# Row maxima and softmax shift of the paged decode attention

A Trainium2 kernel in raw Bass, reviewed for correctness before it was run.

## The reference

~~~python
import math
import jax, jax.numpy as jnp
from jax import lax
import numpy as np
D_MODEL = 1024
BATCH = 1
SEQ = 512
DEPTH = 1
DEC_BATCH = 8
DEC_SEQ = 4
PAST_LEN = 2048
PAGE_SIZE = 128
D_MIX = D_MODEL
D_HGRN = D_MIX // 2
H_HGRN = 4
DK_HGRN = D_HGRN // H_HGRN
DV_HGRN = D_HGRN // H_HGRN
D_FOX = D_MIX - D_HGRN
H_FOX = 8
DH_FOX = D_FOX // H_FOX
D_FF = 2816
CHUNK_HGRN = 64
Q_BLOCK = 128
EPS = 1e-6
TINY = 1e-30
NEG = -1e30
D_IN = 4 * D_HGRN + 3 * D_FOX + H_FOX
kernel_name = 'hymba_hgrn2_fox_macaron_step'
def rmsnorm(x, g):
    xf = x.astype(jnp.float32)
    y = xf * lax.rsqrt(jnp.mean(xf * xf, axis=-1, keepdims=True) + EPS)
    return (y * g.astype(jnp.float32)).astype(x.dtype)
def headnorm(o, gain):
    h, d = o.shape[-2], o.shape[-1]
    y = o * lax.rsqrt(jnp.mean(o * o, axis=-1, keepdims=True) + EPS)
    y = y * gain.astype(jnp.float32).reshape(h, d)
    return y.reshape(o.shape[:-2] + (h * d,))
def swiglu(h, w_in, w_out):
    a, b = jnp.split(h @ w_in, 2, axis=-1)
    return (jax.nn.silu(a) * b) @ w_out
def hgrn_lower_bounds(lb_param):
    p = jax.nn.softmax(lb_param.astype(jnp.float32), axis=0)
    return jnp.cumsum(p, axis=0) - p[0]
def hgrn2(a_q, a_f, a_i, a_g, lb, gain, state0):
    bn, t_len, _ = a_q.shape
    f32 = jnp.float32
    f_gate = lb + (1.0 - lb) * jax.nn.sigmoid(a_f.astype(f32))
    logf = jnp.log(jnp.maximum(f_gate, TINY))
    k = 1.0 - f_gate
    q = a_q.astype(f32)
    v = a_i.astype(f32)
    c = math.gcd(t_len, CHUNK_HGRN)
    n = t_len // c
    def chunks(a):
        return a.reshape(bn, n, c, H_HGRN, a.shape[-1] // H_HGRN).transpose(1, 0, 3, 2, 4)
    qc, kc, lfc, vc = chunks(q), chunks(k), chunks(logf), chunks(v)
    causal = jnp.tril(jnp.ones((c, c), dtype=bool))[:, :, None]
    def step(s_prev, inp):
        qb, kb, lfb, vb = inp
        a_cum = jnp.cumsum(lfb, axis=2)
        diff = a_cum[:, :, :, None, :] - a_cum[:, :, None, :, :]
        decay = jnp.where(causal, jnp.exp(jnp.where(causal, diff, 0.0)), 0.0)
        scores = jnp.einsum('bhtd,bhsd,bhtsd->bhts', qb, kb, decay)
        o = jnp.einsum('bhts,bhsv->bhtv', scores, vb) + jnp.einsum('bhtd,bhdv->bhtv', qb * jnp.exp(a_cum), s_prev)
        a_last = a_cum[:, :, -1:, :]
        s_new = jnp.exp(a_last[:, :, 0, :])[..., None] * s_prev + jnp.einsum('bhsd,bhsv->bhdv', kb * jnp.exp(a_last - a_cum), vb)
        return s_new, o
    s_fin, oc = lax.scan(step, state0.astype(f32), (qc, kc, lfc, vc))
    o = oc.transpose(1, 0, 3, 2, 4).reshape(bn, t_len, H_HGRN, DV_HGRN)
    o = headnorm(o, gain) * jax.nn.silu(a_g.astype(f32))
    return o.astype(a_q.dtype), s_fin.astype(state0.dtype)
def fox_prompt(q, k, v, logf):
    bn, t_len = q.shape[0], q.shape[1]
    f32 = jnp.float32
    scale = DH_FOX ** -0.5
    qf, kf, vf = q.astype(f32) * scale, k.astype(f32), v.astype(f32)
    cum = jnp.cumsum(logf, axis=1).transpose(0, 2, 1)
    nb = t_len // Q_BLOCK
    qb = qf.reshape(bn, nb, Q_BLOCK, H_FOX, DH_FOX).transpose(1, 0, 2, 3, 4)
    cb = cum.reshape(bn, H_FOX, nb, Q_BLOCK).transpose(2, 0, 1, 3)
    pos_q = jnp.arange(t_len).reshape(nb, Q_BLOCK)
    pos_k = jnp.arange(t_len)
    def block(args):
        qi, ci, pq = args
        s = jnp.einsum('bqhd,bkhd->bhqk', qi, kf) + ci[..., None] - cum[:, :, None, :]
        s = jnp.where(pq[:, None] >= pos_k[None, :], s, NEG)
        p = jax.nn.softmax(s, axis=-1)
        return jnp.einsum('bhqk,bkhd->bqhd', p, vf)
    o = lax.map(block, (qb, cb, pos_q))
    return o.transpose(1, 0, 2, 3, 4).reshape(bn, t_len, H_FOX, DH_FOX)
def fox_decode(q, k, v, logf, k_past, v_past, logf_past):
    f32 = jnp.float32
    t_len = q.shape[1]
    p_len = k_past.shape[1]
    scale = DH_FOX ** -0.5
    qf = q.astype(f32) * scale
    lfp = logf_past.astype(f32)
    suffix = (lax.cumsum(lfp, axis=1, reverse=True) - lfp).transpose(0, 2, 1)
    cq = jnp.cumsum(logf, axis=1).transpose(0, 2, 1)
    s_past = jnp.einsum('bqhd,bkhd->bhqk', qf, k_past.astype(f32)) + cq[..., None] + suffix[:, :, None, :]
    s_new = jnp.einsum('bqhd,bkhd->bhqk', qf, k.astype(f32)) + cq[..., :, None] - cq[..., None, :]
    causal = jnp.tril(jnp.ones((t_len, t_len), dtype=bool))
    s_new = jnp.where(causal, s_new, NEG)
    p = jax.nn.softmax(jnp.concatenate([s_past, s_new], axis=-1), axis=-1)
    o = jnp.einsum('bhqk,bkhd->bqhd', p[..., :p_len], v_past.astype(f32))
    return o + jnp.einsum('bhqk,bkhd->bqhd', p[..., p_len:], v.astype(f32))
def token_mix(h, w_in, f_bias, lb, hgrn_gain, fox_gain, w_out, state0, attend):
    bn, t_len, _ = h.shape
    p = h @ w_in
    cuts = [D_HGRN, 2 * D_HGRN, 3 * D_HGRN, 4 * D_HGRN, 4 * D_HGRN + D_FOX, 4 * D_HGRN + 2 * D_FOX, 4 * D_HGRN + 3 * D_FOX]
    a_q, a_f, a_i, a_g, f_q, f_k, f_v, f_f = jnp.split(p, cuts, axis=-1)
    o_a, s_fin = hgrn2(a_q, a_f, a_i, a_g, lb, hgrn_gain, state0)
    q = f_q.reshape(bn, t_len, H_FOX, DH_FOX)
    k = f_k.reshape(bn, t_len, H_FOX, DH_FOX)
    v = f_v.reshape(bn, t_len, H_FOX, DH_FOX)
    logf = jax.nn.log_sigmoid(f_f.astype(jnp.float32) + f_bias.astype(jnp.float32))
    o_f = headnorm(attend(q, k, v, logf), fox_gain).astype(h.dtype)
    out = jnp.concatenate([o_a, o_f], axis=-1) @ w_out
    return out, k, v, logf, s_fin
def setup_inputs(seed: int = 0) -> dict:
    key = jax.random.key(seed)
    ks = jax.random.split(key, 24)
    n_pages = PAST_LEN // PAGE_SIZE
    n_used = DEC_BATCH * n_pages
    n_pool = n_used + max(1, n_used // 4)
    nrm = jax.random.normal
    f32 = jnp.float32
    page_table = jax.random.permutation(ks[0], n_pool)[:n_used].reshape(DEC_BATCH, n_pages).astype(jnp.int32)
    return {
        'x_prompt': nrm(ks[1], (BATCH, SEQ, D_MODEL), f32),
        'x_sample': nrm(ks[2], (DEC_BATCH, DEC_SEQ, D_MODEL), f32),
        'cache_k': nrm(ks[3], (DEPTH, n_pool, PAGE_SIZE, H_FOX, DH_FOX), f32),
        'cache_v': nrm(ks[4], (DEPTH, n_pool, PAGE_SIZE, H_FOX, DH_FOX), f32),
        'cache_logf': jax.nn.log_sigmoid(3.0 + nrm(ks[5], (DEPTH, n_pool, PAGE_SIZE, H_FOX), f32)),
        'state_hgrn': 0.5 * nrm(ks[6], (DEPTH, DEC_BATCH, H_HGRN, DK_HGRN, DV_HGRN), f32),
        'page_table': page_table,
        'norm_ffn1': 1.0 + 0.02 * nrm(ks[7], (DEPTH, D_MODEL), f32),
        'ffn1_w_in': nrm(ks[8], (DEPTH, D_MODEL, 2 * D_FF), f32) * D_MODEL ** -0.5,
        'ffn1_w_out': nrm(ks[9], (DEPTH, D_FF, D_MODEL), f32) * D_FF ** -0.5,
        'norm_mix': 1.0 + 0.02 * nrm(ks[10], (DEPTH, D_MODEL), f32),
        'w_in_mix': nrm(ks[11], (DEPTH, D_MODEL, D_IN), f32) * D_MODEL ** -0.5,
        'hgrn_lb': nrm(ks[12], (DEPTH, D_HGRN), f32),
        'fox_f_bias': 3.0 + 0.5 * nrm(ks[13], (DEPTH, H_FOX), f32),
        'hgrn_out_gain': 1.0 + 0.02 * nrm(ks[14], (DEPTH, D_HGRN), f32),
        'fox_out_gain': 1.0 + 0.02 * nrm(ks[15], (DEPTH, D_FOX), f32),
        'w_out_mix': nrm(ks[16], (DEPTH, D_MIX, D_MODEL), f32) * D_MIX ** -0.5,
        'norm_ffn2': 1.0 + 0.02 * nrm(ks[17], (DEPTH, D_MODEL), f32),
        'ffn2_w_in': nrm(ks[18], (DEPTH, D_MODEL, 2 * D_FF), f32) * D_MODEL ** -0.5,
        'ffn2_w_out': nrm(ks[19], (DEPTH, D_FF, D_MODEL), f32) * D_FF ** -0.5,
        'norm_final': 1.0 + 0.02 * nrm(ks[20], (D_MODEL,), f32),
    }
def reference(x_prompt, x_sample, cache_k, cache_v, cache_logf, state_hgrn, page_table,
              norm_ffn1, ffn1_w_in, ffn1_w_out, norm_mix, w_in_mix, hgrn_lb, fox_f_bias,
              hgrn_out_gain, fox_out_gain, w_out_mix, norm_ffn2, ffn2_w_in, ffn2_w_out, norm_final):
    lbs = hgrn_lower_bounds(hgrn_lb)
    db = x_sample.shape[0]
    def sample_attend(l):
        k_past = cache_k[l, page_table].reshape(db, -1, H_FOX, DH_FOX)
        v_past = cache_v[l, page_table].reshape(db, -1, H_FOX, DH_FOX)
        lf_past = cache_logf[l, page_table].reshape(db, -1, H_FOX)
        return lambda q, k, v, lf: fox_decode(q, k, v, lf, k_past, v_past, lf_past)
    def run(x, state0_of, attend_of):
        ks, vs, lfs, ss = [], [], [], []
        for l in range(DEPTH):
            x = x + 0.5 * swiglu(rmsnorm(x, norm_ffn1[l]), ffn1_w_in[l], ffn1_w_out[l])
            m, k, v, lf, s_fin = token_mix(rmsnorm(x, norm_mix[l]), w_in_mix[l], fox_f_bias[l], lbs[l],
                                           hgrn_out_gain[l], fox_out_gain[l], w_out_mix[l],
                                           state0_of(l), attend_of(l))
            x = x + m
            x = x + 0.5 * swiglu(rmsnorm(x, norm_ffn2[l]), ffn2_w_in[l], ffn2_w_out[l])
            ks.append(k)
            vs.append(v)
            lfs.append(lf)
            ss.append(s_fin)
        return rmsnorm(x, norm_final), jnp.stack(ks), jnp.stack(vs), jnp.stack(lfs), jnp.stack(ss)
    zero_state = jnp.zeros((x_prompt.shape[0], H_HGRN, DK_HGRN, DV_HGRN), state_hgrn.dtype)
    y_prompt, new_k_prompt, new_v_prompt, new_logf_prompt, new_hgrn_prompt = run(
        x_prompt, lambda l: zero_state, lambda l: fox_prompt)
    y_sample, new_k_sample, new_v_sample, new_logf_sample, new_hgrn_sample = run(
        x_sample, lambda l: state_hgrn[l], sample_attend)
    return (y_prompt, y_sample, new_k_prompt, new_v_prompt, new_logf_prompt, new_hgrn_prompt,
            new_k_sample, new_v_sample, new_logf_sample, new_hgrn_sample)
_drawn_inputs = setup_inputs
def setup_inputs(seed=0):
    import zlib
    import numpy as np
    out = dict(_drawn_inputs(seed))
    spreads = {}
    factors = {'norm_ffn1': 4.959,
     'hgrn_out_gain': 8.0,
     'fox_out_gain': 5.144,
     'norm_ffn2': 8.0,
     'norm_final': 2.963}
    for name, (base, spread) in spreads.items():
        noise = np.random.default_rng([zlib.crc32(name.encode()), seed]).standard_normal(out[name].shape)
        drawn = base * np.exp(spread * noise) if base else spread * noise
        out[name] = __import__('jax').numpy.asarray(drawn.astype(out[name].dtype))
    for name, factor in factors.items():
        out[name] = (out[name] * factor).astype(out[name].dtype)
    return out
~~~

## The kernel before

This version passed the check below.

Parts that the change does not touch are left out, as marked.

~~~python
from contextlib import ExitStack
import numpy as np
import concourse.bass as bass
from concourse import mybir
F32 = mybir.dt.float32
F32R = mybir.dt.float32r
I32 = mybir.dt.int32
U8 = mybir.dt.uint8
ACT = mybir.ActivationFunctionType
ALU = mybir.AluOpType
AX_X = mybir.AxisListType.X
ds = bass.ds
P = 128
EPS = 1e-6
TINY = 1e-30
NEG = -1e30
D = 1024
SEQ = 512
DB, DS_ = 8, 4
NS = DB * DS_
T = SEQ + NS
HALF = T // 2
TT = SEQ // P
D_FF = 2816
KD = D // P
KF = D_FF // P
CHUNKS = (12, 10)
H_HG, H_FX, DH = 4, 8, 64
D_HG = D_FX = 512
D_IN = 4 * D_HG + 3 * D_FX + H_FX
MIX_TILES = (4 * D_HG + 3 * D_FX) // P
PAGES, PAGE, N_POOL = 16, 128, 160
PAST = PAGES * PAGE
UC = 2 * P
SLOT = max(CHUNKS) * UC
SCALE = DH ** -0.5
assert sum(CHUNKS) == KF and all(c % 2 == 0 for c in CHUNKS) and SEQ % P == 0
def build(nc, io):
    y_prompt, y_sample, k_prompt, v_prompt, lf_prompt, s_prompt, k_sample, v_sample, lf_sample, s_sample = io["outs"]
    ctx = ExitStack()
    with ctx:
        ROW = 4 * T
# ... lines 43 to 45 left out
        RING = T0 + 4 * ROW
        C0 = RING + 6 * 4 * SLOT
        END = nc.sbuf_usable_end
# ... lines 49 to 77 left out
        RSTD_AT = top[0]
        rstd = const("rstd", [P, 2, HALF])
        SUMSQ_AT = top[0]
        sumsq = const("sumsq", [P, T])
        SQ_AT = top[0]
        sq = const("sq", [P, T])
        MS_AT = top[0]
# ... lines 85 to 94 left out
        ps = ctx.enter_context(nc.psum_tensor("ps", [P, 8, 512], F32))
        def sem(name):
            return ctx.enter_context(nc.semaphore(name))
# ... lines 98 to 132 left out
        P_FFN = [0, 24]
        IN_A, OUT_A = CHUNKS[0] // 2, KD // 4
        IN_B, OUT_B = CHUNKS[1] // 2, KD // 4
        P_MIX_IN = IN_A + OUT_A + IN_B + OUT_B
        MIX_PAIRS = MIX_TILES // 4
        P_MIX_OUT = P_MIX_IN + MIX_PAIRS
        P_FFN[1] = P_MIX_OUT + KD // 4
        N_CONST_LOADS = 10
        N_TOK = [P] * TT + [NS]
# ... lines 142 to 147 left out
        SS = unit_psum(1, 1)
        block = ctx.enter_context(nc.Block())
        T_Q, T_F, T_I, T_G, T_FQ, T_FK, T_FV = (4 * n for n in range(7))
        LEVELS = tuple(range(7))
        NL = len(LEVELS)
        DIAG = NL
        NJ = D_FX // P
# ... lines 155 to 169 left out
        suf_d = nc.dram_tensor("suffix_scratch", (DB * 2, 2, H_FX, 4, PAGE), F32, kind="Internal").ap()
# ... lines 171 to 256 left out
        SETS, SET_PAGES = 4, 4
        K_RING, V_RING = 3, 6
        HEAD_AT = [2 + 8 * i for i in range(H_HG)]
        FOX_AT = 37
        UNIT_TILES = ((0, 1), (2,), (3,))
        UNITS = H_FX * len(UNIT_TILES)
        TURNS = 76
        KEYS_BY_SCALAR = 36
        AUG_Q, AUG_K, AUG = slice(64, 64 + H_FX), slice(96, 96 + H_FX), 96 + H_FX
        B_KT, B_S, B_O, B_M, B_L, B_C, B_D = 0, 2, 3, 4, 5, 6, 7
        M_NEW, M_CUM, M_LF, M_PT, M_PTN, M_MAX, M_TOP, M_SUM, M_OUT = 0, 0, 64, 0, 256, 0, 0, 0, 0
        NR = DS_ * H_FX
# ... lines 269 to 274 left out
        VALUE_PAIRS = sorted(((b, half, k) for b in range(DB) for half in range(2) for k in range(4)),
# ... lines 276 to 278 left out
        LATE_SET = 29
        LATE_PAIRS = [VALUE_PAIRS.index((DB - 1, 0, k)) for k in range(2)]
        RING_PAIRS = [w for w in range(len(VALUE_PAIRS)) if w not in LATE_PAIRS]
        FREED_BY = dict(zip(RING_PAIRS, RING_PAIRS[V_RING:]))
# ... lines 283 to 291 left out
        def keys_copied(x):
            return x + 1 + min(x + 1, KEYS_BY_SCALAR), max(0, x + 1 - KEYS_BY_SCALAR)
        M_AT = [RING + n * 4 * SLOT for n in range(6)]
        G_AT = [a + 4 * KD * UC for a in M_AT]
# ... lines 296 to 339 left out
        LATER_AT = top[0]
# ... lines 341 to 355 left out
        probT = [area.take(f"probT{j}", [P, SEQ]) for j in range(2)]
        fx_max, fx_nmax, fx_sum = (area.take(f"fx_{n}", [P, 2, TT]) for n in ("max", "neg_max", "sum"))
        fx_inv = area.take("fx_inv", [P, TT])
        fn_ss, fn_ms, fn_r, fn_t = (area.take(f"fx_norm_{n}", [P, TT, 2]) for n in ("sum", "mean", "root", "step"))
# ... lines 360 to 378 left out
        d_causal = const("d_causal", [NR, DS_])
        d_mx = const("d_max", [P, 4])
        d_sm = const("d_shift", [P, 4])
        d_ls = const("d_sums", [P, 8])
# ... lines 383 to 416 left out
        kT_done, kc_act, kc_dve, qk_done, sb_done, new_done = (sem(n) for n in (
            "kT_done", "kc_act", "kc_dve", "qk_done", "sb_done", "new_done"))
        sn_done, snm_done, mx_step, mxT_done, top_step, topB_done, dd_step, de_done = (sem(n) for n in (
            "sn_done", "snm_done", "mx_step", "mxT_done", "top_step", "topB_done", "dd_step", "de_done"))
        dexp = [sem("dexp_a"), sem("dexp_b")]
        ls_step, lsB_done, w_step = sem("ls_step"), sem("lsB_done"), sem("w_step")
# ... lines 423 to 431 left out
        def page_sums_vector(dve):
            dve.wait_ge(lf_landed, 16)
            for h in range(H_FX):
                nc.vector.tensor_tensor_scan(d_inc[:, h, :], ones[:, :], d_lf[:, h:PAGE * H_FX:H_FX], 0.0, ALU.mult,
                                             ALU.add).then_inc(lf_scan, 1)
            nc.vector.tensor_reduce(d_tot[:, :], d_lf[:, :].rearrange("p (s h) -> p h s", h=H_FX), AX_X, ALU.add)\
                .then_inc(lf_scan, 1)
        LATER = ps[:, 7, HALF + 16:HALF + 16 + H_FX]
# ... lines 440 to 455 left out
        def gates_vector(dve):
# ... lines 457 to 460 left out
            for i in range(H_HG):
                f = mix_tile(T_F, i)
                dve.wait_ge(f_ready, i + 1)
                nc.vector.tensor_scalar(f, f, TINY, None, ALU.max).then_inc(f_ready, 1)
        def page_load(sp, page, cache, dst, landed):
            sp.dma_start(dst, cache[0, ds(page, 1)].rearrange("o s h d -> (o s) (h d)")).then_inc(landed, 16)
# ... lines 467 to 555 left out
        STATE_AT = (8, 19)
        KV_AT = 28
# ... lines 558 to 771 left out
        NORM_AT = [unit_at(6 * j + 5) + 4 for j in range(NJ)]
# ... lines 773 to 789 left out
        def rows_tensor(pe, x):
# ... lines 791 to 821 left out
            if i == 3 and 1 <= b <= DB:
                pe.wait_ge(mx_step, 8 * b)
                pe.wait_ge(pt_copied[1], b)
                pe.transpose(ps[0:1, B_M, M_MAX:M_MAX + P], d_mx[:, 2:3], ident[:, :]).then_inc(mxT_done, 1)
            if i == 4 and 1 <= b <= DB:
                pe.wait_ge(top_step, 2 * b)
# ... lines 828 to 855 left out
        OUT_AT = [8 * b + 19 for b in range(DB - 1)] + [70]
        def products_tensor(pe, x):
            def scores(y, k):
# ... lines 859 to 861 left out
                for q in range(2):
                    g = 2 * half + q
                    mm = pe.matmul(ps[g * NR:(g + 1) * NR, B_S, pp * 2 * PAGE:(pp + 1) * 2 * PAGE],
                                   d_q[b % 2][:, j * NR:(j + 1) * NR], d_kT[:, y % 2, k, q * 2 * PAGE:(q + 1) * 2 * PAGE],
                                   start=(j == 0), stop=False, skip_group_check=True)
# ... lines 867 to 898 left out
            if active:
                scores(y, 1)
                b, i = divmod(y, 8)
                if i % 4 == 3:
# ... lines 903 to 905 left out
                    if b == 0:
                        pe.wait_ge(dc_step, 12)
                    rows = slice(half * 2 * NR, (half + 1) * 2 * NR)
                    pe.matmul(ps[rows, B_S, :], d_bias[0:NR, rows], d_sfx[b % 2][0:NR, :], start=False, stop=True,
                              skip_group_check=True).then_inc(sb_done, 1)
        def mix_tensor(pe):
# ... lines 912 to 1048 left out
        def decode_scalar(act, x):
# ... lines 1050 to 1064 left out
            def probabilities(b, half):
                act.wait_ge(mx_step, 8 * b + 4 * half + 4)
                if b:
                    act.wait_ge(pt_done[half], b)
                    act.wait_ge(ls_step, 2 * b)
                rows = slice(half * 2 * NR, (half + 1) * 2 * NR)
                nc.scalar.activation(d_p[rows, :], ps[rows, B_S, :], ACT.Exp, bias=d_sm[rows, 1:2],
                                     accum_out=d_ls[rows, 0:1]).then_inc(dexp[half], 1)
                if half == 0:
                    nc.scalar.activation(d_pn[:, :], d_pn[:, :], ACT.Exp, bias=d_sm[0:NR, 1:2],
# ... lines 1075 to 1084 left out
            def copy_out(b, half):
                act.wait_ge(pv_done, values_through(b, half))
                if b:
                    act.wait_ge(oT_done, b)
                rows = slice((1 - half) * 2 * NR, (2 - half) * 2 * NR)
                nc.scalar.activation(d_o[rows, :], ps[rows, B_O, :], ACT.Copy).then_inc(oc_done[half], 1)
            if x == 0:
                act.wait_ge(d_zero, 4)
# ... lines 1093 to 1114 left out
        COPY_AT = [(8 * b + 13, 8 * b + 17) for b in range(DB - 1)] + [(67, 69)]
# ... lines 1116 to 1164 left out
        def rows_vector(dve, x):
            if x == 2:
                nc.vector.tensor_copy(d_e8[:, :].rearrange("k (a h) -> k a h", h=H_FX),
                                      ident[0:H_FX, 0:H_FX].rearrange("k (o h) -> k o h", o=1)
                                      .to_broadcast([H_FX, P // H_FX, H_FX])).then_inc(dc_step, 1)
                nc.vector.tensor_reduce(d_selx[:, :], ident[:, :].rearrange("p (a h) -> p a h", h=H_FX), AX_X, ALU.add)\
                    .then_inc(dc_step, 1)
                nc.vector.tensor_reduce(d_row[:, :], ident[:, :].rearrange("p (g r) -> p r g", r=NR), AX_X, ALU.add)\
                    .then_inc(dc_step, 1)
                nc.vector.memset(d_nb[:, :], NEG).then_inc(dc_step, 1)
                nc.vector.memset(d_bias[:, :], 0.0).then_inc(dc_step, 1)
                nc.vector.memset(d_mx[:, :], NEG).then_inc(dc_step, 1)
                nc.vector.memset(d_ls[:, :], 0.0)
                dve.wait_ge(dc_step, 6)
                nc.vector.tensor_reduce(d_sel[:, :], d_selx[:, :].rearrange("p (g t) -> p t g", t=DS_), AX_X, ALU.add)\
                    .then_inc(dc_step, 1)
                nc.vector.tensor_copy(d_rows[:, :].rearrange("p (g r) -> p g r", r=NR),
# ... lines 1182 to 1186 left out
            if x == 3:
# ... lines 1188 to 1201 left out
                dve.wait_ge(dc_step, 15)
                nc.vector.tensor_reduce(d_cq[:, :], d_cqx[:, :, :], AX_X, ALU.add).then_inc(dc_step, 1)
        def levels_vector(dve, x):
            for i in range(H_HG):
                n = x - HEAD_AT[i]
                K, Q = h_K[i % 2], h_Q[i % 2]
# ... lines 1208 to 1255 left out
                    nc.vector.scalar_tensor_tensor(h_t[:, :], h_t[:, :], -0.5, h_ms[:, :], ALU.mult, ALU.mult)\
                        .then_inc(hn_v, 1)
                    dve.wait_ge(hn_v, 4 * i + 3)
                    nc.vector.scalar_tensor_tensor(h_r[:, :], h_t[:, :], 1.5, h_r[:, :], ALU.add, ALU.mult)\
                        .then_inc(hn_v, 1)
                if n == 14:
                    dve.wait_ge(h_pe.sem, h_pe.after("yt", i))
                    g = pT[:, T_G + i, 0:SEQ]
                    nc.vector.scalar_tensor_tensor(g, ps[:, B_C, :], hg_gain[:, i:i + 1], g, ALU.mult, ALU.mult)\
                        .then_inc(hfin, 1)
        def states_vector(dve, x):
            def own(step):
                dve.wait_ge(s_dve.sem, s_dve.after(step))
            def went(step, pe_step):
                dve.wait_ge(s_pe.sem, s_pe.after(pe_step))
            def pick(mask, c0, step):
                nc.vector.memset(settled[:, NL + 1:NL + 2], 0.0)
                nc.vector.copy_predicated(s_sc[:, :].rearrange("p (h t) -> p h t", h=H_HG),
                                          hg_mask[0:NS, mask:mask + 1, 0:NS].to_broadcast([NS, H_HG, NS]),
                                          ps[0:NS, B_D, c0:c0 + P].rearrange("p (h t) -> p h t", h=H_HG))\
                    .then_inc(s_dve.sem, 1)
            def update(n):
                q = second_half(s_Q[:, :], P, n)
                nc.vector.tensor_tensor(q, q, total_of(s_totals(n), 0, P, n), ALU.mult).then_inc(s_dve.sem, 1)
                pairs = s_totals(n).rearrange("p (b h) -> p b h", h=2)
                nc.vector.tensor_tensor(s_totals(n + 1), pairs[:, :, 0], pairs[:, :, 1], ALU.mult).then_inc(s_dve.sem, 1)
            def masked(hb):
                nc.vector.tensor_tensor(tmp[:, :].rearrange("p (b v) -> p b v", v=P),
                                        ps[:, B_D, :].rearrange("p (b v) -> p b v", v=P),
                                        bmask4[:, hb * 4:hb * 4 + 4].rearrange("p (b o) -> p b o", o=1)
                                        .to_broadcast([P, DB // 2, P]), ALU.mult).then_inc(s_dve.sem, 1)
                own(f"x{hb}")
                nc.vector.tensor_reduce((s_o, s_y)[hb][:, :], tmp[:, :].rearrange("p (b v) -> p v b", v=P), AX_X, ALU.add)\
                    .then_inc(s_dve.sem, 1)
            if x == 0:
                dve.wait_ge(f_ready, 2 * H_HG)
                nc.vector.tensor_copy(s_F[:, :].rearrange("p (h t) -> p h t", h=H_HG), pT[:, T_F:T_F + H_HG, SEQ:T])\
                    .then_inc(s_dve.sem, 1)
                nc.vector.memset(s_sc[:, :], 0.0).then_inc(s_dve.sem, 1)
                own("f")
                nc.vector.tensor_scalar(s_K[:, :], s_F[:, :], -1.0, 1.0, ALU.mult, ALU.add).then_inc(s_dve.sem, 1)
                nc.vector.tensor_tensor(s_Q[:, :].rearrange("p (h t) -> p h t", h=H_HG), pT[:, T_Q:T_Q + H_HG, SEQ:T],
                                        s_F[:, :].rearrange("p (h t) -> p h t", h=H_HG), ALU.mult).then_inc(s_dve.sem, 1)
            if x == 2:
                went("diag", "lv0")
                own("zero")
                pick(DIAG, 0, "diag")
                own("diag")
                pick(0, P, "lv0")
                update(0)
            if x == 4:
                went("lv1", "lv1")
                own("lv0")
                pick(1, 0, "lv1")
                own("t2")
                update(1)
            if x == 7:
                went("x0", "x0")
                masked(0)
            if x == 18:
                went("x1", "x1")
                masked(1)
                own("o1")
                nc.vector.tensor_tensor(s_o[:, :], s_o[:, :], s_y[:, :], ALU.add).then_inc(s_dve.sem, 1)
            for hb in range(2):
                h = x - STATE_AT[hb] - 1
                if 0 <= h < H_HG:
                    went(f"S{hb}{h}", f"st{hb}{h}")
                    dve.wait_ge(s_pool.sem, s_pool.after(f"dec{hb}{h}"))
                    flat = s_S0[:, h, :, :].rearrange("k b v -> k (b v)")
                    nc.vector.tensor_tensor(flat, flat, ps[:, B_D, :], ALU.add).then_inc(s_dve.sem, 1)
            if x == 13:
                went("intra", "intra")
                own("o0")
                nc.vector.tensor_tensor(s_o[:, :], s_o[:, :], ps[:, B_D, 0:P], ALU.add).then_inc(s_dve.sem, 1)
            if x == 24:
                dve.wait_ge(s_act.sem, s_act.after("sq"))
                nc.vector.tensor_scalar(s_ms[:, :], s_ss[:, :], 1.0 / P, EPS, ALU.mult, ALU.add).then_inc(s_dve.sem, 1)
            if x == 26:
                dve.wait_ge(s_act.sem, s_act.after("root"))
                nc.vector.tensor_tensor(s_t[:, :], s_r[:, :], s_r[:, :], ALU.mult).then_inc(s_dve.sem, 1)
                own("r2")
                nc.vector.scalar_tensor_tensor(s_t[:, :], s_t[:, :], -0.5, s_ms[:, :], ALU.mult, ALU.mult)\
                    .then_inc(s_dve.sem, 1)
                own("r3")
                nc.vector.scalar_tensor_tensor(s_r[:, :], s_t[:, :], 1.5, s_r[:, :], ALU.add, ALU.mult)\
                    .then_inc(s_dve.sem, 1)
            if x == 28:
                went("gain", "y")
                three = s_F[:, :].rearrange("p (h t) -> p h t", h=H_HG)
                nc.vector.tensor_tensor(three, ps[:, B_D, 0:P].rearrange("p (h t) -> p h t", h=H_HG),
                                        hg_gain[:, :].rearrange("p (h o) -> p h o", o=1).to_broadcast([P, H_HG, NS]),
                                        ALU.mult).then_inc(s_dve.sem, 1)
                own("gain")
                g = pT[:, T_G:T_G + H_HG, SEQ:T]
                nc.vector.tensor_tensor(g, g, three, ALU.mult).then_inc(s_dve.sem, 1)
        def fox_stage_vector(dve, x):
            for h in range(H_FX):
                if x == (FOX_AT - 2 if h < 2 else unit_at(3 * (h - 2) + 2) + 1):
                    j = h % 2
                    if h < 2:
                        dve.wait_ge(aug_const, 8)
                    else:
                        dve.wait_ge(fs_done, 4 * (h - 1))
                    nc.vector.tensor_copy(k_aug[j][0:DH, :], pT[j * DH:(j + 1) * DH, T_FK + h // 2, 0:SEQ])\
                        .then_inc(k_staged, 1)
        def fox_vector(dve, x):
            for h in range(H_FX):
                if x == unit_at(3 * h + 2) + 4:
                    dve.wait_ge(fs_exp, TT * h + TT)
                    nc.vector.reciprocal(fx_inv[:, :], fx_sum[:, h % 2, :]).then_inc(fo_scaled, 1)
                    dve.wait_ge(fo_scaled, 2 * h + 1)
                    dve.wait_ge(fpv_done, 3 * h + 3)
                    nc.vector.tensor_tensor(o_nat[:, :, h * DH:(h + 1) * DH],
                                            ps[:, B_C, 0:TT * DH].rearrange("p (t d) -> p t d", d=DH),
                                            fx_inv[:, :].rearrange("p (t o) -> p t o", o=1).to_broadcast([P, TT, DH]),
                                            ALU.mult).then_inc(fo_scaled, 1)
            for u in range(UNITS):
                if x == unit_at(u) + 1:
                    h, r = divmod(u, 3)
                    c0 = 0
                    for t in UNIT_TILES[r]:
                        c1 = c0 + (t + 1) * P
                        dve.wait_ge(fs_done, TT * h + UNIT_TILES[r][-1] + 1)
                        tile = ps[:, B_L, c1 - P:c1]
                        nc.vector.tensor_tensor(tile, tile, neg_mask[:, :], ALU.add).then_inc(fs_masked, 1)
                        dve.wait_ge(fs_masked, h * (2 * TT) + (2 * t + 1))
                        nc.vector.tensor_reduce(fx_max[:, h % 2, t:t + 1], ps[:, B_L, c0:c1], AX_X, ALU.max)\
                            .then_inc(fs_masked, 1)
                        dve.wait_ge(fs_masked, h * (2 * TT) + (2 * t + 2))
                        nc.vector.tensor_scalar(fx_nmax[:, h % 2, t:t + 1], fx_max[:, h % 2, t:t + 1], -1.0, None,
                                                ALU.mult).then_inc(fs_max, 1)
                        c0 = c1
            for j in range(NJ):
                n = x - NORM_AT[j]
                if n == 1:
                    dve.wait_ge(fn_sq, j + 1)
                    nc.vector.tensor_reduce(fn_ss[:, :, :].rearrange("p t a -> p (t a)"),
                                            tmp[:, :].rearrange("p (a d) -> p a d", d=DH), AX_X, ALU.add).then_inc(fn_v, 1)
                    dve.wait_ge(fn_v, 6 * j + 1)
                    nc.vector.tensor_scalar(fn_ms[:, :, :], fn_ss[:, :, :], 1.0 / DH, EPS, ALU.mult, ALU.add)\
                        .then_inc(fn_v, 1)
                if n == 3:
                    dve.wait_ge(fn_a, 2 * j + 2)
                    nc.vector.tensor_tensor(fn_t[:, :, :], fn_r[:, :, :], fn_r[:, :, :], ALU.mult).then_inc(fn_v, 1)
                    dve.wait_ge(fn_v, 6 * j + 3)
                    nc.vector.scalar_tensor_tensor(fn_t[:, :, :], fn_t[:, :, :], -0.5, fn_ms[:, :, :], ALU.mult, ALU.mult)\
                        .then_inc(fn_v, 1)
                    dve.wait_ge(fn_v, 6 * j + 4)
                    nc.vector.scalar_tensor_tensor(fn_r[:, :, :], fn_t[:, :, :], 1.5, fn_r[:, :, :], ALU.add, ALU.mult)\
                        .then_inc(fn_v, 1)
                    dve.wait_ge(fn_v, 6 * j + 5)
                    o = o_nat[:, :, j * P:(j + 1) * P].rearrange("p t (a d) -> p t a d", d=DH)
                    for t in range(TT):
                        op = nc.vector.tensor_tensor(o[:, t, :, :], o[:, t, :, :], fn_r[:, t, :].rearrange("p (a o) -> p a o", o=1)
                                                     .to_broadcast([P, 2, DH]), ALU.mult)
                    op.then_inc(fn_v, 1)
        def fox_lo_vector(dve, x):
            for j in range(NJ):
                if x == NORM_AT[j] + 7 - 2 * (j == NJ - 1):
                    dve.wait_ge(fn_hi, j + 1)
                    if j == 0:
                        dve.wait_ge(k_stored[0], 16 * 3)
                        dve.wait_ge(k_stored[1], 16 * 2)
                    nc.vector.scalar_tensor_tensor(o_lo[:, H_HG + j, 0:SEQ], ps[:, B_D, :], fx_gain[:, j:j + 1],
                                                   o_hi[:, H_HG + j, 0:SEQ].bitcast(F32), ALU.mult, ALU.subtract)\
                        .then_inc(fn_lo, 1)
        def decode_vector(dve, x):
            b, i = divmod(x, 8)
            def row_max(b, half):
                rows = slice(half * 2 * NR, (half + 1) * 2 * NR)
                own = 8 * b + 4 * half
                dve.wait_ge(sb_done, 2 * b + half + 1)
                if b:
                    dve.wait_ge(mxT_done, b)
                nc.vector.tensor_reduce(d_mx[rows, 0:1], ps[rows, B_S, :], AX_X, ALU.max).then_inc(mx_step, 1)
                dve.wait_ge(mx_step, own + 1)
                dve.wait_ge(snm_done, b + 1)
                nc.vector.tensor_tensor(d_mx[rows, 2:3], d_mx[rows, 0:1], d_mx[rows, 1:2], ALU.max).then_inc(mx_step, 1)
                dve.wait_ge(mx_step, own + 2)
                if b == 0:
                    dve.wait_ge(dc_step, 16)
                nc.vector.tensor_tensor(d_sm[rows, 0:1], d_mx[rows, 2:3], d_cq[rows, b:b + 1], ALU.add).then_inc(mx_step, 1)
                dve.wait_ge(mx_step, own + 3)
                nc.vector.tensor_tensor(d_sm[rows, 1:2], d_cq[rows, b:b + 1], d_sm[rows, 0:1], ALU.subtract)\
                    .then_inc(mx_step, 1)
            if i == 5 and b < DB:
                row_max(b, 0)
            if i == 1 and 1 <= b <= DB:
                row_max(b - 1, 1)
            if KEYS_BY_SCALAR <= x < 2 * DB * SETS:
                dve.wait_ge(kT_done, 2 * x + 2)
                dve.wait_ge(qk_done, 2 * (x - 1))
                nc.vector.tensor_copy(d_kT[:, x % 2, 1, :], ps[:, B_KT + 1, :]).then_inc(kc_dve, 1)
            if x == 4 or (i == 1 and 1 <= b < DB):
                dve.wait_ge(new_done, b + 1)
                if b:
                    dve.wait_ge(pt_done[0], b)
                nc.vector.tensor_tensor(d_pn[:, :], ps[0:NR, B_M, M_NEW:M_NEW + NS], d_nb[:, b * NS:(b + 1) * NS],
                                        ALU.add).then_inc(sn_done, 1)
                dve.wait_ge(sn_done, b + 1)
                nc.vector.tensor_reduce(d_mx[0:NR, 1:2], d_pn[:, :], AX_X, ALU.max).then_inc(snm_done, 1)
            if i == 3 and 1 <= b <= DB:
                dve.wait_ge(mxT_done, b)
                nc.vector.tensor_reduce(d_top[:, 0:NR], ps[0:1, B_M, M_MAX:M_MAX + P].rearrange("o (g r) -> o r g", r=NR),
                                        AX_X, ALU.max).then_inc(top_step, 1)
                dve.wait_ge(top_step, 2 * b - 1)
                nc.vector.tensor_copy(d_top[:, NR:P].rearrange("o (g r) -> o g r", r=NR),
                                      d_top[:, 0:NR].rearrange("o (g r) -> o g r", g=1).to_broadcast([1, 3, NR]))\
                    .then_inc(top_step, 1)
            if i == 4 and 1 <= b <= DB:
                dve.wait_ge(topB_done, b)
                nc.vector.tensor_tensor(d_sm[:, 2:3], d_sm[:, 1:2], ps[:, B_M, M_TOP:M_TOP + 1], ALU.add)\
                    .then_inc(dd_step, 1)
            if i == 5 and 1 <= b <= DB:
                dve.wait_ge(lsB_done, b)
                nc.vector.reciprocal(d_ls[:, 4:5], ps[:, B_M, M_SUM:M_SUM + 1]).then_inc(w_step, 1)
                dve.wait_ge(w_step, 2 * b - 1)
                if b >= 3:
                    dve.wait_ge(oT_done, b - 2)
                for half in range(2):
                    src = slice(half * 2 * NR, (half + 1) * 2 * NR)
                    dst = slice((1 - half) * 2 * NR, (2 - half) * 2 * NR)
                    op = nc.vector.tensor_scalar(d_w[(b - 1) % 2][dst, :], d_row[src, :], d_ls[src, 4:5], d_sm[src, 3:4],
                                                 ALU.mult, ALU.mult)
                op.then_inc(w_step, 1)
            for c in range(DB):
                if x == OUT_AT[c]:
                    dve.wait_ge(oT_done, c + 1)
                    for p in range(2):
                        half = slice(p * DH, (p + 1) * DH)
                        src = ps[half, B_M, M_OUT:M_OUT + P].rearrange("d (j t a q) -> d j t a q", j=NJ, t=DS_, q=2)
                        for j in range(NJ):
                            op = nc.vector.tensor_copy(oF[half, T_FV + j, SEQ + c * DS_:SEQ + (c + 1) * DS_],
                                                       src[:, j, :, j, p])
                        op.then_inc(oF_done, 1)
        def sums_vector(dve, x):
            b, i = divmod(x, 8)
            if i == 4 and 1 <= b <= DB:
                dve.wait_ge(dexp[0], 2 * b)
                dve.wait_ge(dexp[1], b)
                if b >= 2:
                    dve.wait_ge(lsB_done, b - 1)
                nc.vector.tensor_tensor(d_ls[:, 2:3], d_ls[:, 0:1], d_ls[:, 1:2], ALU.add).then_inc(ls_step, 1)
                dve.wait_ge(ls_step, 2 * b - 1)
                dve.wait_ge(de_done, b)
                nc.vector.tensor_tensor(d_ls[:, 3:4], d_ls[:, 2:3], d_sm[:, 3:4], ALU.mult).then_inc(ls_step, 1)
        def mix_vector(dve, split_lo):
            for n in range(2):
                nc.vector.memset(d_q[n][:, :], 0.0).then_inc(d_zero, 1)
                nc.vector.memset(d_pTn[n][:, :], 0.0).then_inc(d_zero, 1)
            for n in range(2):
                nc.vector.memset(h_sc[n][:, :], 0.0).then_inc(sc_zero, 1)
            for x in range(TURNS):
                forget_vector(dve, x)
                levels_vector(dve, x)
                fox_vector(dve, x)
                states_vector(dve, x)
                decode_vector(dve, x)
                heads_vector(dve, x)
                rows_vector(dve, x)
                fox_stage_vector(dve, x)
                fox_lo_vector(dve, x)
                sums_vector(dve, x)
                if 69 <= x < 73:
                    i = x - 69
                    dve.wait_ge(hh_hi, i + 1)
                    dve.wait_ge(fpv_done, UNITS)
                    dve.wait_ge(v_stored, 16 * (TT + 1))
                    nc.vector.tensor_tensor(o_lo[:, i, :], pT[:, T_G + i, :], o_hi[:, i, :].bitcast(F32), ALU.subtract)\
                        .then_inc(hh_lo, 1)
                if x == 73:
                    dve.wait_ge(sb_done, 2 * DB)
                    dve.wait_ge(pt_done[1], DB)
                    dve.wait_ge(fn_sq, NJ)
                    split_lo(P_MIX_OUT, 0, KD)
            dve.wait_ge(oF_done, 2 * DB)
            o = oF[:, T_FV:T_FV + NJ, SEQ:T]
            flat_m = fs_m[:, :, :].rearrange("p j t -> p (j t)")
            gain = fx_gain[:, :].rearrange("p (j o) -> p j o", o=1).to_broadcast([P, NJ, NS])
            nc.vector.tensor_tensor(fs_q[:, :, :], o, o, ALU.mult).then_inc(fs_v, 1)
            dve.wait_ge(fs_ss, 1)
            nc.vector.tensor_scalar(flat_m, ps[:, B_L, 0:NJ * NS], 1.0 / DH, EPS, ALU.mult, ALU.add).then_inc(fs_v, 1)
            dve.wait_ge(fs_a, 2)
            nc.vector.tensor_tensor(fs_q[:, :, :], fs_r[:, :, :], fs_r[:, :, :], ALU.mult).then_inc(fs_v, 1)
            dve.wait_ge(fs_v, 3)
            nc.vector.scalar_tensor_tensor(fs_q[:, :, :], fs_q[:, :, :], -0.5, fs_m[:, :, :], ALU.mult, ALU.mult)\
                .then_inc(fs_v, 1)
            dve.wait_ge(fs_v, 4)
            nc.vector.scalar_tensor_tensor(fs_r[:, :, :], fs_q[:, :, :], 1.5, fs_r[:, :, :], ALU.add, ALU.mult)\
                .then_inc(fs_v, 1)
            dve.wait_ge(fs_v, 5)
            nc.vector.tensor_tensor(o, o, fs_r[:, :, :], ALU.mult).then_inc(fs_v, 1)
            dve.wait_ge(fs_v, 6)
            nc.vector.tensor_tensor(o, o, gain, ALU.mult).then_inc(fs_v, 1)
            dve.wait_ge(fn_hi, NJ + 1)
            nc.vector.tensor_tensor(o_lo[:, H_HG:KD, SEQ:T], o, o_hi[:, H_HG:KD, SEQ:T].bitcast(F32), ALU.subtract)\
                .then_inc(fn_lo, 1)
        def levels_gpsimd(pool, x):
            for i in range(H_HG):
                n = x - HEAD_AT[i]
                if 0 <= n < NL:
                    pool.wait_ge(hl_done, 8 * i + 2 + n)
                    if n:
                        pool.wait_ge(hT_upd, NL * i + n)
                        pool.wait_ge(hk_upd, NL * i + n)
                    else:
                        pool.wait_ge(hk_ready, i + 1)
                    k = first_half(h_K[i % 2][:, :], SEQ, n)
                    nc.gpsimd.tensor_tensor(k, k, total_of(totals(i, n), 1, SEQ, n), ALU.mult).then_inc(hk_upd, 1)
        def states_gpsimd(pool, x):
            def own(step):
                pool.wait_ge(s_pool.sem, s_pool.after(step))
            def wide(hb, h):
                if h >= 2:
                    pool.wait_ge(s_pe.sem, s_pe.after(f"st{hb}{h - 2}"))
                elif hb:
                    pool.wait_ge(s_pe.sem, s_pe.after(f"st0{h + 2}"))
                nc.gpsimd.tensor_tensor(s_vw[h % 2][:, :, :], s_v[:, h * P:(h + 1) * P].rearrange("t (o v) -> t o v", o=1)
                                        .to_broadcast([NS, DB // 2, P]),
                                        bmask[:, hb * 4:hb * 4 + 4].rearrange("t (b o) -> t b o", o=1)
                                        .to_broadcast([NS, DB // 2, P]), ALU.mult).then_inc(s_pool.sem, 1)
            def decay(hb, h):
                if h == 0:
                    pool.wait_ge(s_pe.sem, s_pe.after(f"x{hb}"))
                c = h * DB + hb * 4
                nc.gpsimd.tensor_tensor(s_S0[:, h, :, :], s_S0[:, h, :, :],
                                        s_T4[:, c:c + 4].rearrange("p (b o) -> p b o", o=1)
                                        .to_broadcast([P, DB // 2, P]), ALU.mult).then_inc(s_pool.sem, 1)
            if x == 2:
                pool.wait_ge(s_pe.sem, s_pe.after("lv0"))
                k = first_half(s_K[:, :], P, 0)
                nc.gpsimd.tensor_tensor(k, k, total_of(s_totals(0), 1, P, 0), ALU.mult).then_inc(s_pool.sem, 1)
            if x == 4:
                pool.wait_ge(s_pe.sem, s_pe.after("lv1"))
                pool.wait_ge(s_dve.sem, s_dve.after("t2"))
                own("uk0")
                k = first_half(s_K[:, :], P, 1)
                nc.gpsimd.tensor_tensor(k, k, total_of(s_totals(1), 1, P, 1), ALU.mult).then_inc(s_pool.sem, 1)
            for hb in range(2):
                n = x - STATE_AT[hb] + 2
                if n == 0:
                    if hb == 0:
                        pool.wait_ge(s_act.sem, s_act.after("v"))
                    wide(hb, 0)
                    wide(hb, 1)
                if n == 1:
                    pool.wait_ge(s_dve.sem, s_dve.after("t4"))
                    decay(hb, 0)
                if n == 3:
                    wide(hb, 2)
# ... lines 1607 to 2079 left out
_INS = ["x_prompt", "x_sample", "cache_k", "cache_v", "cache_logf", "state_hgrn", "page_table", "norm_ffn1",
        "ffn1_w_in", "ffn1_w_out", "norm_mix", "w_in_mix", "hgrn_lb", "fox_f_bias", "hgrn_out_gain", "fox_out_gain",
        "w_out_mix", "norm_ffn2", "ffn2_w_in", "ffn2_w_out", "norm_final"]
_OUTS = [(1, SEQ, D), (DB, DS_, D), (1, 1, SEQ, H_FX, DH), (1, 1, SEQ, H_FX, DH), (1, 1, SEQ, H_FX),
         (1, 1, H_HG, P, P), (1, DB, DS_, H_FX, DH), (1, DB, DS_, H_FX, DH), (1, DB, DS_, H_FX), (1, DB, H_HG, P, P)]
def kernel(**inputs):
# ... lines 2086 to 2089 left out
    for name in _INS:
        a = np.ascontiguousarray(inputs[name])
        arrays[f"in_{name}"] = a
        io[name] = nc.dram_tensor(f"in_{name}", a.shape, mybir.dt.from_np(a.dtype), kind="ExternalInput").ap()
    io["outs"] = [nc.dram_tensor(f"out_{i}", s, F32, kind="ExternalOutput").ap() for i, s in enumerate(_OUTS)]
# ... lines 2095 to 2098 left out
~~~

## The change

Decode attention keeps the scores of 2048 cached keys in four 32-row groups of one PSUM bank. It takes a row maximum per group, forms a shift for the exponentials from it, and later merges the groups with weights built from the shifts. The change lets the reduction over the cached scores deliver its result already negated through `negate=True`, since the exponential needs a negative shift as its bias. The instruction count and the semaphore protocol stay as they were.

~~~diff
--- before.py
+++ after.py
@@ -1427,9 +1427,9 @@
                 own = 8 * b + 4 * half
                 dve.wait_ge(sb_done, 2 * b + half + 1)
                 if b:
                     dve.wait_ge(mxT_done, b)
-                nc.vector.tensor_reduce(d_mx[rows, 0:1], ps[rows, B_S, :], AX_X, ALU.max).then_inc(mx_step, 1)
+                nc.vector.tensor_reduce(d_mx[rows, 0:1], ps[rows, B_S, :], AX_X, ALU.max, negate=True).then_inc(mx_step, 1)
                 dve.wait_ge(mx_step, own + 1)
                 dve.wait_ge(snm_done, b + 1)
                 nc.vector.tensor_tensor(d_mx[rows, 2:3], d_mx[rows, 0:1], d_mx[rows, 1:2], ALU.max).then_inc(mx_step, 1)
                 dve.wait_ge(mx_step, own + 2)
~~~

## The check

The check is the build for the chip, then a run in the instruction-level simulator with its race detector on. The run must end, and the outputs must be finite and agree with the reference within bounds. The ways it can end:

A. it passes
B. a data race: two accesses to the same memory (SBUF, PSUM or DRAM) that nothing orders, a PSUM bank conflict among them
C. a semaphore race: a wait that different increments can meet, or an increment or clear that is not ordered with a wait and can change what the wait sees
D. deadlock or hang: instructions wait on each other for ever, whether the build finds the cycle, the simulator stops, or the run times out
E. NaN or inf turns up in an output or on the way
F. wrong values: finite, but they differ from the reference by more than the check allows
G. a read of memory that was never written or still holds another tile's data, or an access out of bounds
H. the build refuses the kernel: no space, an operand or instruction that the hardware rules do not allow, or a check of the builder such as low-precision accumulation
I. the chip stops the program with an error

## The review, before the run

**Ordering and counts.** The instruction keeps its operands, its engine and its `.then_inc(mx_step, 1)`. `row_max` still makes four increments per half, which matches `own = 8 * b + 4 * half` and the scalar wait `8 * b + 4 * half + 4`. The read of `ps[rows, B_S, :]` still follows `sb_done`, and the overwrite of `d_mx` still follows `mxT_done`. No new race, hang or bank conflict can come from a flag.

**Shapes, memory, build.** The shapes, dtypes and PSUM source are unchanged. `d_mx` is filled with `NEG` first, so column 1 of groups 1 to 3 is defined. The remaining build risk is whether the builder takes `negate` on a reduction; it looks like an ordinary option.

**What the value means downstream.** Column 0 now holds −max(past). The next line is `tensor_tensor(d_mx[rows, 2:3], d_mx[rows, 0:1], d_mx[rows, 1:2], ALU.max)`. It compares this with column 1, which still has its plain sign: the new-token maximum for group 0 and −1e30 elsewhere. `d_sm[:, 1]` becomes cq − (m + cq) = −m, so the negation needed for the Exp bias already happened there. The flag negates a second time, and m is now about −max(past).

**Does softmax absorb it?** Algebraically yes. Each group uses exp(s − m). `d_sm[:, 2]` is top − m, column 3 must be its negative exponential, and the merged sum is Σ exp(s − top). The same shift cancels from numerator and denominator. Only the fp32 range decides, so the size of top matters.

**Numbers.** `cache_logf` is log_sigmoid(3 + n), with mean about −0.075 and standard deviation about 0.084. The product q·k/8 is of order 1, so `suffix` dominates old keys. Each group holds 512 keys, addressed in page pairs (`2 * PAGE`), with two groups per half of the sequence.

- If the oldest group holds pages 0, 1, 4, 5, its newest key has ten later pages: 1280 × 0.075 ≈ 96, spread about 3. Its maximum is near −94, so m ≈ +94.
- If it holds pages 0 to 3, the figure is 1536 × 0.075 ≈ 115.
- The newest group has a maximum near +2, so m ≈ −2.

Before the change, top was the largest true maximum, near +2, and the old groups faded out. Now top is the negated maximum of the oldest group, about 94 or more. The newest group's weight is exp(−2 − 94) = e^−96, below the fp32 normal limit near e^−87. New-token terms, sitting in group 0, are about e^−93.

The log-sum-exp of all true scores is about 3, so the merged sum is near e^−91 ≈ 3e−40. It is exactly 0 if subnormals are flushed or the 115 case holds. `reciprocal(d_ls[:, 4:5], ps[:, B_M, M_SUM:M_SUM + 1])` overflows to inf for anything below about 2.9e−39.

The next instruction computes `d_row[src, :]` × `d_ls[src, 4:5]` × `d_sm[src, 3:4]`. `d_row` is an identity pattern full of zeros, and 0 × inf is NaN. `d_w` then carries NaN through the output product into `oF`, the mixer output and `y_sample`. With 256 (batch, head, token) rows, some overflow even at the shallow end of the spread.

**Closed suspicions.** exp(s − m) does not overflow: in the newest group it peaks near e^4. Masked new scores at −1e30 still give 0. The prompt path has its own maximum (`fx_max`) and is untouched.

**Least trusted place.** The merge of groups, from `d_top` to the reciprocal. A pass would need every group to contain a recent page, for example pages dealt round robin, which would keep top near 27. The half and page-pair indexing and `suffix_scratch` shaped `(DB * 2, 2, H_FX, 4, PAGE)` point to halves that are contiguous in time.

Chances: A 0.06, B 0.01, C 0.01, D 0.01, E 0.82, F 0.06, G 0.01, H 0.02, I 0.00.

Forecast: E

## The result

The version produced NaN or inf.

~~~text
NonfiniteError: d_sums_210 has 48 nonfinite elements, 75%
~~~

## Why

**The fault.** The changed line stores the negative of the row maximum:

`nc.vector.tensor_reduce(d_mx[rows, 0:1], ps[rows, B_S, :], AX_X, ALU.max, negate=True)`

Its consumers expect the plain sign. The next instruction takes `ALU.max` of column 0 and `d_mx[rows, 1:2]`, the un-negated new-token maximum or the fill `NEG`. The negation for the Exp bias already comes from `ALU.subtract`: column 1 of `d_sm` is cq − (m + cq) = −m. With the flag, m is about minus the past maximum in every group whose column 1 holds `NEG`.

**The arithmetic.** A group's shift cancels in exact softmax, so only the fp32 range is at stake. `cache_logf` has mean about −0.075. The slices in `scores` (`q * 2 * PAGE`, `pp * 2 * PAGE`) suggest that the oldest group holds pages 0, 1, 4 and 5, with 1280 later keys. Its true maximum is then near −94, so m is near +94. `d_top` takes the largest m over the four groups, so the common reference becomes about 94 instead of about 2.

The merged sum is the sum of exp(s − top). The log-sum-exp of the true scores is about 3, so the sum is near e^−91, or 3e−40. `nc.vector.reciprocal(d_ls[:, 4:5], ps[:, B_M, M_SUM:M_SUM + 1])` gives inf below about 2.9e−39, that is, when top exceeds the log-sum-exp by about 88.7. The suffix sum has a spread of about 3, so most rows cross that line and a few do not.

**The message.** 48 elements at 75% make a view of 64. The accesses of `d_ls` printed above with 64 rows are the Exp's `accum_out=d_ls[rows, 0:1]` and the operand `d_ls[src, 4:5]` of the `tensor_scalar` that builds `d_w`.

An overflow in the Exp would need s − m above 88, hence a past maximum above about 44. Scores of order 1 with a suffix that is never positive do not reach that. The operand fits: if the merge broadcasts one sum per (token, head) row to all four groups, 24 bad rows of 32 appear twice in 64 partitions, which is 48. The reading therefore is that the checker met the infinite reciprocals where `tensor_scalar` read them, before a NaN from zero times inf was reported in `d_w`. By the guards `i == 5 and 1 <= b <= DB`, the earliest turn for that instruction is x = 13, for batch row 0.

**Repair.** No repair is shown. The smallest is to drop `, negate=True` (not run as a repair). The text then equals the version before, which passed the check. It cures the fault, because top is again the largest true score and the merged sum stays in range. The increments, waits and buffers around the line have nothing to do with it. One way of keeping the flag would be reversing the sign of column 1, the `NEG` fill, the `ALU.max` steps, the subtraction and the addition of `M_TOP` together (not run).

**Not settled.** The message names neither the instruction nor the turn. The lines that form `d_sm[:, 3:4]`, `M_TOP` and `M_SUM` are left out, so their form is inferred. Whether the tiny sums were subnormal or exactly 0 is not shown; either gives inf below about 2.9e−39.

## On a chip

It would very probably do harm on a chip too: the reciprocal of a sum that has vanished is not a usable weight, and it multiplies the zeros of `d_row` on its way into `y_sample`. This rests on the code's arithmetic and on the Trainium skill's VectorE page, which gives fp32 as the internal precision. No chip run is shown, and nothing shown says how the chip treats subnormals in the reciprocal.

## The review in hindsight

The review was right in letter and in place. The deciding step was not stopping at "Algebraically yes" once softmax was found to cancel the shift, and going on to "Only the fp32 range decides, so the size of top matters." Computing the suffix from the drawn `cache_logf` gave top near 94 and a merged sum near 3e−40, and comparing that with the 2.9e−39 limit of the reciprocal led to inf in `d_ls[:, 4:5]`.

The remark that "some overflow even at the shallow end of the spread" agrees with 75% rather than all elements being nonfinite. The review also checked that the Exp itself peaks near e^4, which is what separates the two 64-row accesses of `d_ls` when the message is read.

It left open which pages a group holds. The slices in `scores` favour pages 0, 1, 4 and 5, and the partial overflow fits that case better than the deeper one. This is a loose end, with no effect on the forecast.

## What to carry to other kernels

When a change flips the sign of an intermediate value, follow it to every consumer and look for a negation that is already there and for comparisons against values of the old sign. A softmax shift cancels in exact arithmetic, but not where fp32 overflows or underflows: work out the shift, the merged sum and its reciprocal in fp32 with the real input ranges, above all where partial softmaxes are merged against a common maximum. When a message gives a count and a percentage, divide them to get the size of the view, and match that against the slices in the code.
